# A change to a kernel

A Trainium2 kernel in raw Bass. Each change is traced through the code before it is run; then its result is given, and at the end why.

## The inputs

From the reference program:

~~~python
D_MODEL = 1024
BATCH = 1
SEQ = 1024
DEPTH = 1
GRID_W = 64
CTX_LEN = 256
EPS = 1e-6
CONV_CH = 256
CONV_WIDTH = 31
GDN_HEADS = 4
GDN_DK = 64
GDN_DV = 64
GDN_WIDTH = GDN_HEADS * GDN_DV
GDN_QKV = 2 * GDN_HEADS * GDN_DK + GDN_WIDTH
SHORT_CONV = 5
GDN_CHUNK = 64
HEAD_DIM = 64
ATTN_Q_HEADS = 8
ATTN_KV_HEADS = 2
ATTN_GROUP = ATTN_Q_HEADS // ATTN_KV_HEADS
ATTN_WIDTH = ATTN_Q_HEADS * HEAD_DIM
Q_BLOCK = 128
ROPE_THETA = 10000.0
MIX_WIDTH = CONV_CH + GDN_WIDTH + ATTN_WIDTH
N_GROUPS = 4
EXPERTS_PER_GROUP = 8
N_EXPERTS = N_GROUPS * EXPERTS_PER_GROUP
TOP_K = 2
D_EXPERT = 512
MOE_BLOCK = 128
IN_SIZES = (GDN_QKV, 2 * GDN_HEADS, 2 * GDN_HEADS,
            ATTN_KV_HEADS * HEAD_DIM, ATTN_KV_HEADS * HEAD_DIM,
            CONV_CH, CONV_CH, GDN_WIDTH, ATTN_WIDTH)
CTX_STATE_COLS = GDN_QKV + 4 * GDN_HEADS + 2 * ATTN_KV_HEADS * HEAD_DIM
D_IN = CTX_STATE_COLS + 2 * CONV_CH + GDN_WIDTH + ATTN_WIDTH
kernel_name = "hybrid_conv_deltanet_gqa_hmoe_dit"
~~~

The reference program's inputs, by name, type and shape:

~~~text
x: float32 [1, 1024, 1024]
c: float32 [1, 1024]
ctx: float32 [1, 256, 1024]
c_ctx: float32 [1024]
mod_w: float32 [1, 1024, 6144]
mod_b: float32 [1, 6144]
norm1_g: float32 [1, 1024]
norm2_g: float32 [1, 1024]
w_in: float32 [1, 1024, 2320]
conv_dw_w: float32 [1, 31, 256]
conv_dw_b: float32 [1, 256]
conv_ln_g: float32 [1, 256]
conv_ln_b: float32 [1, 256]
conv_pw_w: float32 [1, 256, 256]
conv_pw_b: float32 [1, 256]
gdn_conv_w: float32 [1, 5, 768]
gdn_a_log: float32 [1, 2, 4]
gdn_dt_bias: float32 [1, 2, 4]
gdn_norm_g: float32 [1, 64]
attn_q_norm_g: float32 [1, 64]
attn_k_norm_g: float32 [1, 64]
w_out: float32 [1, 1024, 1024]
router_group_w: float32 [1, 1024, 4]
router_group_b: float32 [1, 4]
router_expert_w: float32 [1, 1024, 32]
router_expert_b: float32 [1, 32]
expert_w_gate: float32 [1, 32, 1024, 512]
expert_w_up: float32 [1, 32, 1024, 512]
expert_w_down: float32 [1, 32, 512, 1024]
final_norm_g: float32 [1024]
~~~

## The kernel

This version passes the check below. Parts that the changes do not touch are left out, as marked.

~~~python
from contextlib import ExitStack
import concourse.bass as bass
from concourse import mybir
F32 = mybir.dt.float32
F32R = mybir.dt.float32r
I32 = mybir.dt.int32
U32 = mybir.dt.uint32
ALU = mybir.AluOpType
ACT = mybir.ActivationFunctionType
AX = mybir.AxisListType
P = 128
D = 1024
KT = D // P
L, LC = 1024, 256
NT, NCT = L // P, LC // P
# ... lines 16 to 25 left out
def constants():
# ... lines 27 to 35 left out
    row = np.repeat(np.arange(L // 64), 64).astype(np.float32)
# ... lines 37 to 47 left out
def trunk(nc, x, c, ctx_in, c_ctx, mod_w, mod_b, norm1_g, norm2_g, w_in,
# ... lines 49 to 53 left out
    with ctx:
        live = []
        def sem(name):
            live.append(nc.alloc_semaphore(name))
            return live[-1]
# ... lines 59 to 64 left out
        arena = ctx.enter_context(nc.sbuf_tensor("arena", [P, CUT], F32))
        small = ctx.enter_context(nc.sbuf_tensor("small", [P, ALL - CUT], F32))
        psum = ctx.enter_context(nc.psum_tensor("psum", [P, 8, 512], F32))
        def at(kb, *dims, dt=F32):
            n = 1
            for d in dims:
                n *= d
            o = int(kb * 256)
            v = arena[:, o:o + n] if o < CUT else small[:, o - CUT:o - CUT + n]
            if dt != F32:
                v = v.bitcast(dt)
            if len(dims) == 2:
                v = v.rearrange("p (a b) -> p a b", a=dims[0])
            elif len(dims) == 3:
                v = v.rearrange("p (a b c) -> p a b c", a=dims[0], b=dims[1])
            elif len(dims) == 4:
                v = v.rearrange("p (a b c d) -> p a b c d", a=dims[0], b=dims[1], c=dims[2])
            return v
# ... lines 83 to 108 left out
        ident = at(199.75, P)
# ... lines 110 to 114 left out
        ssq, rstd = at(o + .375, 16), at(o + .4375, 16)
        epst = at(o + .5, 1)
# ... lines 117 to 126 left out
        NX = 19 + NE + 5
        xn_dram = nc.dram_tensor("normed_rows", (L, D), F32).ap()
        y_dram = nc.dram_tensor("expert_out", (NX * P, D), F32).ap()
        gate_dram = nc.dram_tensor("gate_rows", (2, D), F32).ap()
        s_small, s_id = sem("s_small"), sem("s_id")
        s_x = [sem(f"s_x{i}") for i in range(TA)]
        s_w12, s_w12b, s_wkv, s_w3, s_modb = sem("s_w12"), sem("s_w12b"), sem("s_wkv"), sem("s_w3"), sem("s_modb")
        s_ring = [sem(f"s_ring{i}") for i in range(3)]
        s_pads, s_cs = sem("s_pads"), sem("s_cs")
        s_slice, s_modrow, s_cols, s_colv = sem("s_slice"), sem("s_modrow"), sem("s_cols"), sem("s_colv")
        s_gates = sem("s_gates")
        s_ssq, s_std, s_rstd, s_xn = sem("s_ssq"), sem("s_std"), sem("s_rstd"), sem("s_xn")
        s_pj, s_pja, s_pjd = sem("s_pj"), sem("s_pja"), sem("s_pjd")
        s_tap, s_tapt, s_tapv, s_col, s_gain, s_rope = (sem("s_" + n) for n in ("tap", "tapt", "tapv", "col", "gain", "rope"))
        s_pad2, s_sc, s_silu, s_conv = (sem("s_" + n) for n in ("pad2", "sc", "silu", "conv"))
        s_kv, s_ssk, s_stdk, s_kn = (sem("s_" + n) for n in ("kv", "ssk", "stdk", "kn"))
        s_sqp, s_ssq2, s_std2, s_rec, s_vq, s_pq = (sem("s_" + n) for n in ("sqp", "ssq2", "std2", "rec", "vq", "pq"))
        s_ones, s_mean, s_xc, s_sqc, s_var, s_lstd, s_lrec, s_ln, s_hc = (
            sem("s_" + n) for n in ("ones", "mean", "xc", "sqc", "var", "lstd", "lrec", "ln", "hc"))
# ... lines 146 to 159 left out
        s2_kt, s2_ktv, s2_ktl, s2_zo, s2_zk, s2_zero, s2_idr = (
            sem("s2_" + n) for n in ("kt", "ktv", "ktl", "zo", "zk", "zero", "idr"))
        s2_t, s2_qt, s2_a, s2_nm, s2_row, s2_rowv = (sem("s2_" + n) for n in ("t", "qt", "a", "nm", "row", "rowv"))
        s2_hi, s2_qs, s2_hi2, s2_qs2 = sem("s2_hi"), sem("s2_qs"), sem("s2_hi2"), sem("s2_qs2")
        s2_zrow, s2_fill, s2_pw = sem("s2_zrow"), sem("s2_fill"), sem("s2_pw")
        s2_st, s2_exp, s2_pv, s2_first, s2_add, s2_den, s2_rec, s2_o = (
            sem("s2_" + n) for n in ("st", "exp", "pv", "first", "add", "den", "rec", "o"))
        s2_part = sem("s2_part")
        s2_pwm, s2_out, s2_ev = sem("s2_pwm"), sem("s2_out"), sem("s2_ev")
# ... lines 169 to 200 left out
        def evac_jobs(eng, me, n0, n1):
            for n in range(n0, n1):
# ... lines 203 to 210 left out
                if kind == "xT":
                    a0, na = GROUPS[i]
                    w = 1 if i == 0 else 0
                    dst, src = hT[:, j, a0 * P:(a0 + na) * P], b[:, 0:na * P]
                    if e == "A":
                        nc.scalar.activation(dst, src, ACT.Identity, bias=colB1[:, j, w:w + 1],
                                             scale=colA1[:, j, w:w + 1]).then_inc(done, 1)
# ... lines 218 to 231 left out
                if kind == "qkv":
                    t0, nt = CHUNKS[j]
                    o = 2 + t0 + (4 if j else 0)
                    dst, src = qkvT[:, i, o:o + nt], b[:, 0:nt]
                elif kind == "kv":
                    nc.scalar.activation(ab[:, i, :], b[:, 0:16], ACT.Copy)
                    dst, src = kvtok[:, i, :], b[:, 16:272]
# ... lines 239 to 241 left out
                elif kind == "q":
# ... lines 243 to 245 left out
                    dst, src = qtok[:, i, :], b
                if e == "A":
                    nc.scalar.activation(dst, src, ACT.Copy).then_inc(done, 1)
                else:
                    nc.vector.tensor_copy(dst, src).then_inc(done, 1)
# ... lines 251 to 286 left out
        def split_queries(eng, e, n, hi, split, before_):
            hh, h = divmod(n, QH)
            src, dst = qn[:, hh * 4:hh * 4 + 4, h, :], q_hl[n % 4]
            if n >= 4:
                eng.wait_ge(s2_row, n - 3)
            e.tensor_copy(dst[:, :, 0:64], src).then_inc(hi, 1)
            eng.wait_ge(hi, before_ + 1)
            e.tensor_tensor(dst[:, :, 64:128], src, dst[:, :, 0:64], ALU.subtract).then_inc(split, 1)
# ... lines 295 to 345 left out
        def _(sp):
            sp.dma_start(ident, cst[:, 0:P]).then_inc(s_id, 16)
# ... lines 348 to 395 left out
        def _(pool):
            nc.gpsimd.memset(eps_h[:, 0:1], EPS)
            nc.gpsimd.memset(eps_h[:, 1:2], 64 * EPS)
            nc.gpsimd.memset(epst, EPS).then_inc(s_pads, 1)
# ... lines 400 to 437 left out
        def _(act):
# ... lines 439 to 441 left out
            for a in range(TA):
# ... lines 443 to 445 left out
                nc.scalar.activation(at(194.75, D), xin[:, a, :], ACT.Square,
                                     accum_out=ssq[:, a:a + 1]).then_inc(s_ssq, 1)
                if a in (1, 5, 9):
# ... lines 449 to 451 left out
                    nc.scalar.activation(rstd[:, a0:a0 + na], ssq[:, a0:a0 + na], ACT.Sqrt, bias=epst,
                                         scale=1.0 / D).then_inc(s_std, 1)
# ... lines 454 to 467 left out
            nc.scalar.activation(idr, ident, ACT.Copy).then_inc(s2_idr, 1)
            act.wait_ge(s_ssk, 1)
            nc.scalar.activation(ssh[:, 64:84], ssh[:, 64:84], ACT.Sqrt, bias=eps_h[:, 0:1], scale=1.0 / HD).then_inc(s_stdk, 1)
# ... lines 471 to 476 left out
            for t in range(NT):
# ... lines 478 to 480 left out
                nc.scalar.activation(v, v, ACT.Sqrt, bias=eps_h[:, 1:2], scale=1.0).then_inc(s_std2, 1)
                if t == 0:
                    for hh in range(2):
                        act.wait_ge(s_var, hh + 1)
                        nc.scalar.activation(lstd[hh], psum[:, 2 * hh, :], ACT.Sqrt, bias=eps_h[:, 0:1]).then_inc(s_lstd, 1)
# ... lines 486 to 488 left out
            for m in range(2):
                nc.scalar.activation(cacc[:, m], cacc[:, m], ACT.Silu,
                                     bias=ccol[:, 2, m:m + 1], scale=ccol[:, 1, m:m + 1]).then_inc(s_hc, 1)
# ... lines 492 to 501 left out
        def _(dve):
# ... lines 503 to 528 left out
            for g, (a0, na) in enumerate(GROUPS):
                dve.wait_ge(s_std, g + 1)
                nc.vector.reciprocal(rstd[:, a0:a0 + na], rstd[:, a0:a0 + na]).then_inc(s_rstd, 1)
                dve.wait_ge(s_rstd, g + 1)
                for a in range(a0, a0 + na):
                    nc.vector.tensor_scalar(xin[:, a, :], xin[:, a, :], rstd[:, a:a + 1], None, ALU.mult).then_inc(s_xn, 1)
# ... lines 535 to 588 left out
            def layer_norm(hh):
                dve.wait_ge(s_lstd, hh + 1)
                nc.vector.reciprocal(lstd[hh], lstd[hh]).then_inc(s_lrec, 1)
# ... lines 592 to 623 left out
            for t in range(NT):
# ... lines 625 to 632 left out
                nc.vector.reciprocal(rsh[:, 8 * t:8 * t + 8], ssh[:, 8 * t:8 * t + 8]).then_inc(s_rec, 1)
# ... lines 634 to 654 left out
        def _(pe):
# ... lines 656 to 663 left out
            def mod_columns(g):
# ... lines 665 to 669 left out
                for h in {0: (0, 1), 1: (1,), 2: (0,)}[g]:
                    for k in range(KT):
                        o = (h * KT + k) * 2
                        row = modrow[0:2, h * D:(h + 1) * D]
                        cols = row[:, k * P:(k + 1) * P] if g == 0 else row[:, k::KT]
# ... lines 675 to 782 left out
        def _(sp):
            sp.dma_start(wpw, conv_pw_w.rearrange("a (k p) n -> p (a k) n", p=P)).then_inc(s2_pw, 16)
            sp.wait_ge(s2_zrow, 1)
            sp.dma_start(y_dram.rearrange("(p b) (a n) -> p (b a) n", p=P, n=256),
                         zrow.unsqueeze(1).broadcast_to([P, NX * D // 256, 256])).then_inc(s2_fill, 16)
            sp.wait_ge(s2_pw, 16)
            sp.wait_ge(s2_fill, 16)
        @b2.gpsimd
        def _(pool):
            nc.gpsimd.memset(zrow, 0.0).then_inc(s2_zrow, 1)
            for p in range(PAIRS):
                for j in range(3, KTL):
                    for b in range(2):
                        k = 2 * (KTL - 3) * p + 2 * (j - 3) + b
                        pool.wait_ge(s2_exp, order2(p, j, b) + 1)
                        if j == 3:
                            pool.wait_ge(s2_first, 2 * p + b + 1)
                        else:
                            pool.wait_ge(s2_add, k - 1)
                        nc.gpsimd.tensor_tensor(acc[:, p % 2, b], acc[:, p % 2, b], pT[:, order2(p, j, b) % 8], ALU.add
                                                ).then_inc(s2_add, 1)
                    if p + 2 < PAIRS and j in (4, 6):
                        n = heads_of(p + 2)[j == 6]
                        split_queries(pool, nc.gpsimd, n, s2_hi2, s2_qs2, n - SPLIT_DVE)
        @b2.vector
        def _(dve):
# ... lines 809 to 818 left out
            def inverse(p, half_):
# ... lines 820 to 824 left out
                nc.vector.reciprocal(inv[:, c_], psum[:, MISC, c_]).then_inc(s2_rec, 1)
# ... lines 826 to 848 left out
        def _(act):
# ... lines 850 to 864 left out
            for p in range(PAIRS):
                more = p + 1 < PAIRS
                for jj in range(KTL // 2):
# ... lines 868 to 880 left out
                    if p < 4 and jj == 4:
                        m, hh = p % 2, p // 2
                        act.wait_ge(s2_pwm, p + 1)
                        nc.scalar.activation(convT[:, m, hh * 512:(hh + 1) * 512], psum[:, MISC, :], ACT.Identity,
                                             bias=ccol[:, 3, m:m + 1]).then_inc(s2_out, 1)
# ... lines 886 to 1018 left out
        def sems(names):
            return (sem("s3_" + n) for n in names.split())
        s3_cst, s3_row, s3_one, s3_clear = sems("cst row one clear")
# ... lines 1022 to 1027 left out
        s3_low = [sem("s3_low0"), sem("s3_low1")]
        s3_sys, s3_base, s3_back, s3_inv = ([sem(f"s3_{n}{g}") for g in range(2)] for n in ("sys", "base", "back", "inv"))
# ... lines 1030 to 1038 left out
        def half(c_):
# ... lines 1040 to 1158 left out
        def _(act):
# ... lines 1160 to 1177 left out
            nc.scalar.activation(gy, gy, ACT.Ln, bias=1.0).then_inc(s3_abs, 1)
# ... lines 1179 to 1183 left out
            nc.scalar.activation(v[:, :, 1], v[:, :, 1], ACT.Sqrt, bias=e2[:, 0:1], scale=1.0).then_inc(s3_stdn, 1)
# ... lines 1185 to 1194 left out
            def decayed(t):
# ... lines 1196 to 1198 left out
                nc.scalar.activation(decay[:, t % 2], decay[:, t % 2], ACT.Exp, scale=-1.0).then_inc(s3_D, 1)
# ... lines 1200 to 1213 left out
            def merged(t, level):
                act.wait_ge(s3_WT, 2 * t + 1 + level)
                for c_ in range(2):
                    last = nc.scalar.activation(WT_[half(c_), t % 2], bank(4 * (t % 2) + c_)[half(c_)], ACT.Copy)
                last.then_inc(s3_WTv, 1)
            def corner(t):
                act.wait_ge(s3_R32, t + 1)
                for c_ in range(2):
                    r = slice(64 * c_ + 32, 64 * c_ + 64)
                    last = nc.scalar.activation(X_all[r, t, 4:8, 0:32], bank(4 * (t % 2) + 2 + c_)[r, 4:8, 0:32], ACT.Copy)
                last.then_inc(s3_T1, 1)
            def outputs(t):
# ... lines 1226 to 1229 left out
                for c_ in range(2):
                    last = nc.scalar.activation(wT_all[:, t, :, half(c_)], bank(b0 + c_)[:, 0:4], ACT.Copy)
# ... lines 1232 to 1246 left out
        def _(dve):
# ... lines 1248 to 1331 left out
            chain(nc.vector.reciprocal(ssn, ssn))
# ... lines 1333 to 1351 left out
            def inverse(t):
                b0 = 4 * (t % 2)
                dve.wait_ge(s3_RT, t + 1)
                for c_ in range(2):
                    r = half(c_)
# ... lines 1357 to 1359 left out
                for c_ in range(2):
                    r = half(c_)
                    last = nc.vector.tensor_tensor(X_all[r, t], X_all[r, t], bank(b0 + 2 + c_)[r], ALU.add)
                last.then_inc(s3_X, 1)
            def corner(t):
                dve.wait_ge(s3_R32, t + 1)
                for c_ in range(2):
                    r = slice(64 * c_, 64 * c_ + 32)
                    last = nc.vector.tensor_copy(XT_all[r, t, 0:4, 32:64], bank(4 * (t % 2) + 2 + c_)[r, 0:4, 32:64])
                last.then_inc(s3_T0, 1)
            def outputs(t):
                dve.wait_ge(s3_u, t + 1)
                for c_ in range(2):
                    r = half(c_)
# ... lines 1374 to 1382 left out
        def _(pe):
            for t in range(TA):
# ... lines 1385 to 1388 left out
                for m in range(4):
                    last = nc.tensor.transpose(psum[:, 2 * t % 4, m * P:(m + 1) * P], qkvT[:, m, o:o + P], ident)
                last.then_inc(s3_tr, 1)
                for m in range(2):
                    last = nc.tensor.transpose(psum[:, (2 * t + 1) % 4, m * P:(m + 1) * P], qkvT[:, 4 + m, o:o + P], ident)
# ... lines 1394 to 1401 left out
            for c_ in range(2):
                r = half(c_)
                for d in range(2):
                    last = nc.tensor.matmul(psum[half(d), 5 + 2 * c_, 256:256 + TA * NH].rearrange("p (t h) -> p t h", h=NH),
                                            onesf[r, 0:64], gx[r, :, d], start=True, stop=True)
            last.then_inc(s3_pre, 1)
            def transposed(t):
# ... lines 1409 to 1414 left out
                for a in range(2 if lat(t) else 1):
                    for m in range(2):
                        v = tok[:, t, 1 - a].rearrange("p h d -> p (h d)")[:, m * P:(m + 1) * P]
                        i = 2 * a + m
                        nc.tensor.transpose(psum[:, 0, i * P:(i + 1) * P], v, ident)
                pe.wait_ge(s3_kb, t + 1)
                for i in range(4):
                    last = nc.tensor.transpose(psum[:, 1, i * P:(i + 1) * P],
                                               kb[:, 2 * i:2 * i + 2].rearrange("p h n -> p (h n)"), ident)
# ... lines 1424 to 1430 left out
            def gram(t):
# ... lines 1432 to 1435 left out
                for d in range(2):
                    for hh in range(2):
                        for c_ in range(2):
                            for hp in range(2):
                                k_, b_ = kT[half(hp), hh, half(c_)], bT[half(hp), 2 * d + hh, half(c_)]
                                lhs, rhs = (b_, k_) if d == 0 else (k_, b_)
                                n = 2 * d + hh
                                last = nc.tensor.matmul(psum[half(c_), 2 + hp, n * HD:(n + 1) * HD], lhs, rhs,
# ... lines 1444 to 1452 left out
                for hh in range(2):
                    for c_ in range(2):
                        for hp in range(2):
                            last = nc.tensor.matmul(psum[half(c_), 4 + hp, hh * HD:(hh + 1) * HD],
                                                    kT[half(hp), hh, half(c_)], kT[half(hp), 2 + hh, half(c_)],
# ... lines 1458 to 1466 left out
            def blocks(b, t, lhs, rhs, which=range(8)):
                for a in which:
                    for c_ in range(2):
                        r = half(c_)
# ... lines 1471 to 1504 left out
            def outputs(t):
# ... lines 1506 to 1511 left out
                for d in range(2):
                    for h in range(NH):
                        for c_ in range(2):
                            r = half(c_)
                            last = nc.tensor.matmul(psum[half(d), b0 + c_, h * HD:(h + 1) * HD], kvb[r, d, h, 0:64],
                                                    inverse_t(d, h, r), start=True, stop=True)
                last.then_inc(s3_w, 1)
                if lat(t):
                    pe.wait_ge(s3_qg, t + 1 - NCT)
                    for h in range(NH):
                        o = 256 + h % 2 * P
                        last = nc.tensor.transpose(psum[:, b0 + h // 2, o:o + P], qg[:, h].rearrange("p d n -> p (d n)"), ident)
                    last.then_inc(s3_qgt, 1)
                for d in range(2):
                    for h in range(NH):
                        for c_ in range(2):
                            r = half(c_)
# ... lines 1529 to 1542 left out
        third.close()
# ... lines 1544 to 1547 left out
        x1 = at(65, NT, D)
# ... lines 1549 to 1554 left out
        fourth = ExitStack()
        b4 = fourth.enter_context(nc.Block())
        def sems4(names):
            return (sem("s4_" + n) for n in names.split())
# ... lines 1559 to 1561 left out
        s4_v, s4_oss, s4_std, s4_y, s4_yt, s4_yv, s4_mm, s4_ev, s4_res = sems4("v oss std y yt yv mm ev res")
        s4_ssq, s4_rms, s4_rrms, s4_xn = sems4("ssq rms rrms xn")
        @b4.sync
        def _(sp):
            for k in range(KT):
                sp.dma_start(wo[k], w_out[0, k * P:(k + 1) * P, :]).then_inc(s4_wo, 16)
            sp.wait_ge(s4_o, 2 * 16)
            sp.wait_ge(s4_S, 2 * STEPS)
            sp.dma_start(gate1, drow(gate_dram[0:1, :])).then_inc(s4_g1, 16)
            sp.dma_start(xr, x.rearrange("a (t p) n -> p (a t) n", p=P)).then_inc(s4_x, 16)
        @b4.gpsimd
        def _(pool):
            nc.gpsimd.memset(S_, 0.0).then_inc(s4_zero, 1)
            for i in range(STEPS):
                for d in range(2):
                    t, c_ = chunk_of(i, d)
                    r = slice(64 * c_, 64 * c_ + 64)
                    rd = slice(64 * d, 64 * d + 64)
                    n = 2 * i + d
                    if n:
                        pool.wait_ge(s4_kd, n)
                    if i >= 2:
                        pool.wait_ge(s4_up, 2 * (i - 2) + d + 1)
                        if d == 0:
                            pool.wait_ge(s4_up, 2 * (i - 2) + 2)
                    nc.gpsimd.tensor_tensor(kd[r, i % 2], tok[r, t, 1], heads(ekd[r, t, d]), ALU.mult).then_inc(s4_kd, 1)
                if i:
                    pool.wait_ge(s4_S, 2 * i)
                else:
                    pool.wait_ge(s4_zero, 1)
                pool.wait_ge(s4_kd, 2 * i + 2)
                for d in range(2):
                    t, c_ = chunk_of(i, d)
                    rd = slice(64 * d, 64 * d + 64)
                    if d:
                        pool.wait_ge(s4_Sg, 2 * i + 1)
                    nc.gpsimd.tensor_tensor(Sg[rd], S_[rd, i % 2], heads(glb[rd, c_, t]), ALU.mult).then_inc(s4_Sg, 1)
        @b4.scalar
        def _(act):
            for i in range(4, STEPS):
                for d in range(2):
                    t, c_ = chunk_of(i, d)
                    r = slice(64 * c_, 64 * c_ + 64)
                    n = 2 * (i - 4) + d
                    act.wait_ge(s4_o1, n + 1)
                    if n >= 4:
                        act.wait_ge(s4_o, n - 2 if d == 0 else n - 3)
                    nc.scalar.activation(o1s[r, i % 2].rearrange("p h n -> p (h n)"), psum[r, 4 + d, 0:256], ACT.Copy
                                         ).then_inc(s4_o1c, 1)
            act.wait_ge(s4_oss, 1)
            nc.scalar.activation(oss, oss, ACT.Sqrt, bias=epst, scale=1.0 / HD).then_inc(s4_std, 1)
            for n in range(4):
                m, hh = divmod(n, 2)
                act.wait_ge(s4_yt, n + 1)
                nc.scalar.activation(gdnT[:, m, hh * 512:(hh + 1) * 512], psum[:, n, :], ACT.Copy).then_inc(s4_yv, 1)
            for t in range(NT):
                act.wait_ge(s4_res, 2 * t + 2)
                if t:
                    act.wait_ge(s4_ssq, t)
                nc.scalar.activation(psum[:, 0:2, :].rearrange("p a n -> p (a n)"), x1[:, t], ACT.Square,
                                     accum_out=ssq[:, t:t + 1]).then_inc(s4_ssq, 1)
                act.wait_ge(s4_ssq, t + 1)
                nc.scalar.activation(rstd[:, t:t + 1], ssq[:, t:t + 1], ACT.Sqrt, bias=epst, scale=1.0 / D
                                     ).then_inc(s4_rms, 1)
        @b4.vector
        def _(dve):
# ... lines 1628 to 1631 left out
            for i in range(STEPS):
                for d in range(2):
                    t, c_ = chunk_of(i, d)
                    r = slice(64 * c_, 64 * c_ + 64)
# ... lines 1636 to 1643 left out
                for d in range(2):
                    t, c_ = chunk_of(i, d)
                    rd = slice(64 * d, 64 * d + 64)
# ... lines 1647 to 1655 left out
                if i >= 4:
                    for d in range(2):
                        t, c_ = chunk_of(i, d)
                        r = slice(64 * c_, 64 * c_ + 64)
# ... lines 1660 to 1670 left out
            chain(nc.vector.reciprocal(oss, oss))
# ... lines 1672 to 1677 left out
            def normalise(t):
                dve.wait_ge(s4_rms, t + 1)
                nc.vector.reciprocal(rstd[:, t:t + 1], rstd[:, t:t + 1]).then_inc(s4_rrms, 1)
# ... lines 1681 to 1683 left out
                nc.vector.tensor_scalar(xn[t], x1[:, t], rstd[:, t:t + 1], None, ALU.mult).then_inc(s4_xn, 1)
            for n in range(2 * NT):
                t, hh = divmod(n, 2)
                cols = slice(hh * 512, (hh + 1) * 512)
                dve.wait_ge(s4_mm, n + 1)
                nc.vector.tensor_tensor(x1[:, t, cols], psum[:, 4 + n % 4, :], gate1[:, cols], ALU.mult).then_inc(s4_ev, 1)
                dve.wait_ge(s4_ev, n + 1)
                nc.vector.tensor_tensor(x1[:, t, cols], x1[:, t, cols], xr[:, t, cols], ALU.add).then_inc(s4_res, 1)
# ... lines 1692 to 1695 left out
        def _(pe):
            pe.wait_ge(s4_zero, 1)
            for i in range(STEPS):
                for d in range(2):
                    t, c_ = chunk_of(i, d)
                    r, rd = slice(64 * c_, 64 * c_ + 64), slice(64 * d, 64 * d + 64)
# ... lines 1702 to 1708 left out
                if i >= 4:
                    for d in range(2):
                        t, c_ = chunk_of(i, d)
                        r, rd = slice(64 * c_, 64 * c_ + 64), slice(64 * d, 64 * d + 64)
# ... lines 1713 to 1718 left out
                for d in range(2):
                    t, c_ = chunk_of(i, d)
                    r, rd = slice(64 * c_, 64 * c_ + 64), slice(64 * d, 64 * d + 64)
# ... lines 1722 to 1729 left out
                if i >= 4:
                    for d in range(2):
                        t, c_ = chunk_of(i, d)
                        r = slice(64 * c_, 64 * c_ + 64)
# ... lines 1734 to 1753 left out
            for n in range(4):
                m, hh = divmod(n, 2)
                for t in range(4):
                    last = nc.tensor.transpose(psum[:, n, t * P:(t + 1) * P],
                                               otok[:, hh * 4 + t, 2 * m:2 * m + 2].rearrange("p h n -> p (h n)"), ident)
# ... lines 1759 to 1765 left out
        fourth.close()
# ... lines 1767 to 1781 left out
        NS = len(STEPS6)
        SHARED = {s for s in range(1, NS) if STEPS6[s] == STEPS6[s - 1]}
# ... lines 1784 to 1805 left out
        before = at(172, NT + 1, NE)
# ... lines 1807 to 1821 left out
        slot1, slot2 = at(202.75, NT, dt=I32), at(202.875, NT, dt=I32)
        exs, loop_e, loop_n = at(203, NE, dt=I32), at(203.25, NE + 1, dt=I32), at(203.5, 1, dt=I32)
        spill_e = at(203.53125, SPILL, dt=I32)
        NB = NX
        table, loop_rows, loop_mark = at(193, NB, dt=I32), at(193.5, 1, dt=I32), at(193.75, NE + 3)
# ... lines 1827 to 1834 left out
        fifth = ExitStack()
        b5 = fifth.enter_context(nc.Block())
        def sems5(names):
            return (sem("s5_" + n) for n in names.split())
# ... lines 1839 to 1841 left out
        s5_sel, s5_rank, s5_slot, s5_ord = sems5("sel rank slot ord")
# ... lines 1843 to 1848 left out
        s6_w = [sem(f"s6_w{i}") for i in range(NR)]
        s6_G, s6_U, s6_D = sem("s6_G"), sem("s6_U"), sem("s6_D")
        s6_xg, s6_col = sem("s6_xg"), sem("s6_col")
# ... lines 1852 to 1854 left out
        done6 = {"G": s6_G, "U": s6_U, "D": s6_D}
        from6 = {"G": gw, "U": uw, "D": dw}
        order6 = []
        for s in range(NS):
# ... lines 1859 to 1861 left out
        place6 = {k: (i % NR, i // NR + 1, order6[i - NR] if i >= NR else None) for i, k in enumerate(order6)}
        def last_use(s):
            return s + 1 if s + 1 in SHARED else s
        LOOP_SLOT = {"G": place6["G", NS - 1, 0], "U": place6["U", NS - 1, 0], "D": place6["D", NS - 2, 0]}
        LOOP_SLOT = {kind: (slot, max(n for s_, n, _ in place6.values() if s_ == slot))
                     for kind, (slot, _, _) in LOOP_SLOT.items()}
        LAST_SLOT = len(order6) % NR, len(order6) // NR + 1, order6[-NR]
        assert LAST_SLOT[0] not in [slot for slot, _ in LOOP_SLOT.values()]
        def expert_in(sp, kind, s, h):
            slot, n, before_ = place6[kind, s, h]
# ... lines 1872 to 1878 left out
            sp.dma_start(ring6[slot], from6[kind][:, bass.ds(ex, 1)].rearrange("p e f -> p (e f)")).then_inc(s6_w[slot], 16)
        EARLY6 = 5
        @b5.sync
        def _(sp):
            sp.dma_start(wr[:, :, 0:NG], router_group_w.rearrange("a (p k) n -> p (a k) n", p=P)).then_inc(s5_wr, 16)
            sp.dma_start(wr[:, :, NG:], router_expert_w.rearrange("a (p k) n -> p (a k) n", p=P)).then_inc(s5_wr, 16)
            sp.dma_start(rbias[:, 0:NG], drow(router_group_b)).then_inc(s5_wr, 16)
            sp.dma_start(rbias[:, NG:], drow(router_expert_b)).then_inc(s5_wr, 16)
            sp.dma_start(early, cst[:, M_EARLY * P:(M_EARLY + 1) * P]).then_inc(s5_early, 16)
            for t in range(NT):
                sp.dma_start(xn_dram[t * P:(t + 1) * P, :], xn[t]).then_inc(s5_xn, 16)
            sp.wait_ge(s5_ex, 1)
            sp.wait_ge(s5_l, 1)
            for kind, s, h in order6[:EARLY6]:
                expert_in(sp, kind, s, h)
        @b5.gpsimd
        def _(pool):
            e = nc.gpsimd
            e.memset(zer, 0.0)
            e.memset(ones5, 1.0)
            e.memset(loop_zero, 0)
            e.memset(gpad, NEG)
            f = dict(allow_small_or_imprecise_dtypes=True)
            e.iota(e_row, [[1, NE]], base=0, channel_multiplier=0, **f)
            e.iota(g_row, [[1, NG], [0, EPG]], base=0, channel_multiplier=0, **f)
            e.iota(j_row, [[P, 8]], base=0, channel_multiplier=0, **f)
            e.iota(b_row, [[1, NE]], base=0, channel_multiplier=0, **f)
            e.iota(rev_row, [[-1, NE]], base=NE - 1, channel_multiplier=0, **f)
            e.iota(rev_col, [[0, 1]], base=NE - 1, channel_multiplier=-1, **f)
            e.iota(blk_edge, [[P, NB + 1]], base=0, channel_multiplier=0, **f)
            e.iota(lane_row, [[1, P]], base=0, channel_multiplier=0, **f)
            e.iota(tok_col, [[P, NT]], base=0, channel_multiplier=1, **f)
            e.iota(e_col, [[0, 1]], base=0, channel_multiplier=1, **f).then_inc(s5_iota, 1)
            e.iota(loop_y, [[1, NE + 1]], base=LOOP_ROW // P + SPILL - 1, channel_multiplier=0, **f).then_inc(s5_iota, 1)
            pool.wait_ge(s5_iota, 2)
            e.iota(loop_y[:, 0:1], [[0, 1]], base=first_row(NS - 1) // P, channel_multiplier=0, **f).then_inc(s5_iota, 1)
        @b5.scalar
        def _(act):
            for n in range(2 * KT):
                hh, k = divmod(n, KT)
                if k % 2 == 0:
                    act.wait_ge(s5_t, n + 1)
                    nc.scalar.activation(h2T[:, hh, k], psum[:, n % 4, :], ACT.Identity, bias=colB2[:, k:k + 1],
                                         scale=colA2[:, k:k + 1]).then_inc(s5_ta, 1)
            for hh in range(2):
                act.wait_ge(s5_lt, hh + 1)
                nc.scalar.activation(lgT[0:NG + NE, hh], psum[0:NG + NE, 4 + hh, :], ACT.Copy).then_inc(s5_ltc, 1)
            act.wait_ge(s5_le, 1)
            nc.scalar.activation(gexp, gexp, ACT.Exp).then_inc(s5_exp, 1)
            act.wait_ge(s5_le, 2)
            nc.scalar.activation(e2, e2, ACT.Exp).then_inc(s5_e2, 1)
            act.wait_ge(s5_tab, 1)
            nc.scalar.activation(table, psum[:, 4, 0:NB], ACT.Copy).then_inc(s5_table, 1)
            nc.scalar.activation(wtab, psum[:, 4, NB:2 * NB], ACT.Copy)
            nc.scalar.activation(loop_w[:, 1:], psum[:, 4, 2 * NB - NL:2 * NB], ACT.Copy)
            b = NB + first_row(NS - 1) // P
            nc.scalar.activation(loop_w[:, 0:1], psum[:, 4, b:b + 1], ACT.Copy).then_inc(s5_table, 1)
        @b5.vector
        def _(dve):
# ... lines 1938 to 1993 left out
            chain(e.reciprocal(w1, wsum))
# ... lines 1995 to 2028 left out
            def wide(row):
                return row.unsqueeze(1).broadcast_to([P, NT, NE])
# ... lines 2031 to 2035 left out
            for sel, sf, slot in ((sel1, slf1, slot1), (sel2, slf2, slot2)):
                chain(e.tensor_tensor(sel, sel, pos, ALU.mult))
                chain(e.tensor_reduce(sf, sel, AX.X, ALU.add))
                e.tensor_copy(slot, sf).then_inc(s5_slot, 1)
            dve.wait_ge(s5_xn, 16 * NT)
            for n, (sf, w) in enumerate(((slf1, w1), (slf2, w2))):
# ... lines 2042 to 2059 left out
            r = STEPS6[NS - 1][0][3]
# ... lines 2061 to 2063 left out
        def _(pe):
            for n in range(2 * KT):
# ... lines 2066 to 2071 left out
                for t in range(4):
                    last = nc.tensor.transpose(psum[:, n % 4, t * P:(t + 1) * P],
                                               xn[4 * hh + t][:, k::KT], ident)
# ... lines 2075 to 2084 left out
            for t in range(NT):
                pe.wait_ge(s5_ltc, t // 4 + 1)
                last = nc.tensor.matmul(psum[:, 6, t * ne:(t + 1) * ne],
                                        lgT[0:ne, t // 4, (t % 4) * P:(t % 4 + 1) * P], ident[0:ne, 0:ne],
# ... lines 2089 to 2108 left out
        fifth.close()
        xg = at(177, D)
        xT = at(181, KT, P)
        hid, hT = at(185, FE), at(189, FT, P)
        ye = at(194.5, D)
        gate2 = at(187, 512), at(191, 512)
        sixth = ExitStack()
        b6 = sixth.enter_context(nc.Block())
# ... lines 2117 to 2122 stand in the diff
            if isinstance(b, int):
                return rows[b * P:(b + 1) * P, :]
            return rows.rearrange("(b p) n -> b p n", p=P)[bass.ds(b, 1)].rearrange("b p n -> (b p) n")
        def rows_of(s):
            return first_row(s) // P if isinstance(s, int) and s < NS else s + (LOOP_ROW // P + SPILL - NS)
        @b6.sync
        def _(sp):
            sp.wait_ge(s5_loop, 1)
            for s in range(NS):
                for kind, u in (("G", s), ("U", s), ("D", s - 1)):
                    if u >= 0 and u not in SHARED:
                        for h in range(WIDTH[u]):
                            if order6.index((kind, u, h)) >= EARLY6:
                                expert_in(sp, kind, u, h)
            n = trips(sp)
            def loop_in(kind, i, at_):
                slot = LOOP_SLOT[kind][0]
                ex = sp.value_load(loop_e[0:1, bass.ds(at_, 1)], min_val=0, max_val=NE - 1)
                sp.wait_ge(done6[kind], i + (NS if kind != "D" else NS - 1))
                sp.dma_start(ring6[slot], from6[kind][:, bass.ds(ex, 1)].rearrange("p e f -> p (e f)")
                             ).then_inc(s6_w[slot], 16)
            with sp.Fori(0, n) as i:
                loop_in("G", i, i + 1)
                loop_in("U", i, i + 1)
                loop_in("D", i, i)
            ex = sp.value_load(loop_e[0:1, bass.ds(n, 1)], min_val=0, max_val=NE - 1)
# ... lines 2149 to 2154 stand in the diff
                b = rows_of(s)
                if isinstance(b, int):
                    which = table[:, b:b + 1]
                else:
                    which = loop_rows
                    col = table[:, bass.ds(b, 1)]
                    nc.gpsimd.tensor_tensor(loop_rows, col, loop_zero, ALU.add).then_inc(s6_col, 1)
                    pool.wait_ge(s6_col, s - NS)
                    nc.gpsimd.tensor_tensor(loop_mark[:, bass.ds(s - NS, 1)], epst, epst, ALU.add)
                nc.gpsimd.indirect_dma_start(xg, None, xn_dram[:, :], bass.IndirectOffsetOnAxis(ap=which, axis=0)
                                             ).then_inc(s6_xg, 16)
            pool.wait_ge(s5_table, 1)
            pool.wait_ge(s5_xn, 16 * NT)
            rows_in(0)
            for s in range(1, NS + 1):
                pool.wait_ge(s6_X, s)
                rows_in(s)
            n = trips(pool)
            with pool.Fori(0, n) as i:
# ... lines 2174 to 2180 stand in the diff
                act.wait_ge(s6_X, s + 1)
                for k in range(4):
                    last = nc.scalar.activation(xT[:, k], psum[:, 2, k * P:(k + 1) * P], ACT.Identity,
                                                bias=colB2[:, k:k + 1], scale=colA2[:, k:k + 1])
                last.then_inc(s6_xA, 1)
            def gate(s):
                act.wait_ge(s6_G, s + 1)
                nc.scalar.activation(hid, psum[:, 0, :], ACT.Silu).then_inc(s6_sg, 1)
            def hidden(s):
                act.wait_ge(s6_H, s + 1)
                nc.scalar.activation(hT, psum[:, 6, :].rearrange("p (k n) -> p k n", k=FT), ACT.Copy).then_inc(s6_hT, 1)
            def result(s):
                act.wait_ge(s6_yD, s + 1)
                if isinstance(s, int):
                    b = first_row(s) // P
                else:
                    b = act.value_load(loop_y[0:1, bass.ds(s - (NS - 1), 1)], min_val=0, max_val=NX - 1)
                act.dma_start(row_block(y_dram, b), ye).then_inc(s6_yst, 16)
            def step(s):
                gate(s)
                tokens(s + 1)
                if not isinstance(s, int) or s:
                    result(s - 1)
                hidden(s)
            for hh in range(2):
                act.dma_start(gate2[hh], drow(gate_dram[1:2, 512 * hh:512 * hh + 512])).then_inc(s6_g2, 16)
            tokens(0)
            for s in range(NS):
                step(s)
            n = trips(act)
# ... lines 2211 to 2216 stand in the diff
            dve.wait_ge(s6_g2, 32)
            def tokens(s):
                dve.wait_ge(s6_X, s + 1)
                for k in range(4, 8):
                    last = nc.vector.tensor_scalar(xT[:, k], psum[:, 3, (k - 4) * P:(k - 3) * P],
                                                   colA2[:, k:k + 1], colB2[:, k:k + 1], ALU.mult, ALU.add)
                last.then_inc(s6_xD, 1)
            def hidden(s):
# ... lines 2225 to 2227 left out
            def result(s, stored):
                dve.wait_ge(s6_D, s + 1)
# ... lines 2230 to 2233 left out
                else:
                    w = loop_w[:, bass.ds(s - (NS - 1), 1)]
# ... lines 2236 to 2240 left out
                hidden(s)
                tokens(s + 1)
                if not isinstance(s, int) or s:
                    result(s - 1, None if isinstance(s, int) and s == 1 else (s - 1) * 16)
            tokens(0)
            for s in range(NS):
                step(s)
            n = trips(dve)
# ... lines 2249 to 2254 stand in the diff
                pe.wait_ge(s6_xg, (s + 1) * 16)
                for k in range(KT):
                    last = nc.tensor.transpose(psum[:, 2 + k // 4, (k % 4) * P:(k % 4 + 1) * P], xg[:, k::KT], ident)
                last.then_inc(s6_X, 1)
            def product(bank, lhs, ws, n, cols):
                for k in range(n):
                    for first, width, w in ws:
                        m = 32 if width == 96 else width
                        for c in range(first, first + width, m):
                            last = nc.tensor.matmul(psum[c:c + m, bank, :], lhs[:, k, c:c + m],
                                                    w.rearrange("p (k f) -> p k f", k=n)[:, k, cols],
                                                    start=k == 0, stop=k == n - 1)
                return last
            def landed(kind, s):
                ws = []
                if isinstance(s, int) and s < NS:
                    for h, (first, width, _, _) in enumerate(STEPS6[s]):
                        slot, n, _ = place6[kind, owner(s), h]
                        pe.wait_ge(s6_w[slot], 16 * n)
                        ws.append((first, width, ring6[slot]))
                else:
                    slot, n = LOOP_SLOT[kind]
                    pe.wait_ge(s6_w[slot], (s + (n + 1 - (NS if kind != "D" else NS - 1))) * 16)
                    ws.append((0, P, ring6[slot]))
                return ws
            def gate(s):
# ... lines 2281 to 2284 left out
                product(0, xT, landed("G", s), KT, slice(0, FE)).then_inc(s6_G, 1)
            def up(s):
                if not isinstance(s, int) or s:
                    pe.wait_ge(s6_h, s)
                product(1, xT, landed("U", s), KT, slice(0, FE)).then_inc(s6_U, 1)
            def down(s, ws=None):
# ... lines 2291 to 2294 left out
                for hh in range(2):
                    last = product(4 + hh, hT, ws, FT, slice(512 * hh, 512 * hh + 512))
                last.then_inc(s6_D, 1)
            def hidden(s):
# ... lines 2299 to 2301 left out
                for k in range(FT):
                    last = nc.tensor.transpose(psum[:, 6, k * P:(k + 1) * P], hid[:, k::FT], ident)
# ... lines 2304 to 2308 left out
                if before_ is not None:
                    down(before_)
                hidden(s)
            tokens(0)
            for s in range(NS):
                step(s, s - 1 if s else None)
            n = trips(pe)
            with pe.Fori(0, n) as i:
                step(i + NS, i + (NS - 1))
# ... lines 2318 to 2372 stand in the diff
        "router_group_w", "router_group_b", "router_expert_w", "router_expert_b",
        "expert_w_gate", "expert_w_up", "expert_w_down", "final_norm_g"]
def kernel(**inputs):
    import numpy as np
    import concourse.bacc as bacc
    from concourse.bass_utils import run_bass_kernel_spmd
    nc = bacc.Bacc("TRN2", target_bir_lowering=False, num_devices=1)
    arrays, args = {}, []
# ... lines 2381 to 2389 left out
~~~

## The check

Each version is built for the chip and then run in the instruction-level simulator with its race detector on. The run must end, and the outputs must be finite and agree with the reference within bounds. A version can fail by a data race, a semaphore race, a deadlock, NaN or inf, wrong values, a read of memory that it has not written, or a refusal by the build. The simulator fills memory that was never written with NaN and refuses most reads of bytes that still belong to an earlier tile.

## Change 1, to the kernel above

~~~diff
--- before.py
+++ after.py
@@ -2117,6 +2117,16 @@
         def sems6(names):
             return (sem("s6_" + n) for n in names.split())
         s6_X, s6_xA, s6_xD, s6_sg, s6_h, s6_H, s6_hT, s6_yD, s6_yst, s6_g2 = sems6("X xA xD sg h H hT yD yst g2")
+        y1, y2 = at(0, NT, D), at(32, NT, D)
+        gainF = at(101, D)
+        sq7 = at(113, D)
+        yo = at(117, NT, D)
+        rows_mark, stores_mark = at(194, 1), at(194.125, 1)
+        s7_y = [sem(f"s7_y{t}") for t in range(NT)]
+        s7_row, s7_sum, s7_pe, s7_x2, s7_ssq, s7_std, s7_rstd, s7_out, s7_st = (
+            sem("s7_" + n) for n in "row sum pe x2 ssq std rstd out st".split())
+        PE_SUMS = (1, 3, 5, 6)
+        SUM_BANK = {t: 6 * (i % 2) for i, t in enumerate(PE_SUMS)}
         def trips(eng):
             return eng.value_load(loop_n[0:1, 0:1], min_val=1, max_val=NE)
         def row_block(rows, b):
@@ -2149,6 +2159,12 @@
             slot, _, before_ = LAST_SLOT
             sp.wait_ge(done6[before_[0]], last_use(before_[1]) + 1)
             sp.dma_start(ring6[slot], dw[:, bass.ds(ex, 1)].rearrange("p e f -> p (e f)")).then_inc(s6_w[slot], 16)
+            sp.wait_ge(s6_D, n + NS)
+            sp.dma_start(gainF, final_norm_g.partition_broadcast(P)).then_inc(s7_row, 16)
+            for t in range(NT):
+                sp.wait_ge(s7_out, t + 1)
+                sp.dma_start(out[0, t * P:(t + 1) * P, :], yo[:, t]).then_inc(s7_st, 16)
+            sp.wait_ge(s7_st, 16 * NT)
         @b6.gpsimd
         def _(pool):
             def rows_in(s):
@@ -2174,7 +2190,13 @@
                 pool.wait_ge(s6_X, i + (NS + 1))
                 rows_in(i + (NS + 1))
             pool.wait_ge(s6_xg, (n + (NS + 1)) * 16)
+            nc.gpsimd.tensor_tensor(rows_mark, epst, epst, ALU.add)
             pool.wait_ge(s6_yst, (n + NS) * 16)
+            nc.gpsimd.tensor_tensor(stores_mark, epst, epst, ALU.add)
+            for t in range(NT):
+                for dst, slot in ((y1, slot1), (y2, slot2)):
+                    nc.gpsimd.indirect_dma_start(dst[:, t], None, y_dram[:, :],
+                                                 bass.IndirectOffsetOnAxis(ap=slot[:, t:t + 1], axis=0)).then_inc(s7_y[t], 16)
         @b6.scalar
         def _(act):
             def tokens(s):
@@ -2211,6 +2233,13 @@
             with act.Fori(0, n) as i:
                 step(i + NS)
             result(n + (NS - 1))
+            for t in range(NT):
+                act.wait_ge(s7_x2, t + 1)
+                if t:
+                    act.wait_ge(s7_ssq, t)
+                nc.scalar.activation(sq7, x1[:, t], ACT.Square, accum_out=ssq[:, t:t + 1]).then_inc(s7_ssq, 1)
+                act.wait_ge(s7_ssq, t + 1)
+                nc.scalar.activation(rstd[:, t:t + 1], ssq[:, t:t + 1], ACT.Sqrt, bias=epst, scale=1.0 / D).then_inc(s7_std, 1)
         @b6.vector
         def _(dve):
             dve.wait_ge(s5_table, 2)
@@ -2249,6 +2278,30 @@
             with dve.Fori(0, n) as i:
                 step(i + NS)
             result(n + (NS - 1), (n + (NS - 1)) * 16)
+            def rows_added(t):
+                if t in SUM_BANK:
+                    dve.wait_ge(s7_pe, PE_SUMS.index(t) + 1)
+                    for hh in range(2):
+                        half = x1[:, t, 512 * hh:512 * hh + 512]
+                        last = nc.vector.tensor_tensor(half, half, psum[:, SUM_BANK[t] + hh, :], ALU.add)
+                else:
+                    dve.wait_ge(s7_y[t], 32)
+                    nc.vector.tensor_tensor(x1[:, t], x1[:, t], y1[:, t], ALU.add).then_inc(s7_sum, 1)
+                    dve.wait_ge(s7_sum, len([u for u in range(t + 1) if u not in SUM_BANK]))
+                    last = nc.vector.tensor_tensor(x1[:, t], x1[:, t], y2[:, t], ALU.add)
+                last.then_inc(s7_x2, 1)
+            for t in range(NT + 1):
+                if t < NT:
+                    rows_added(t)
+                if t:
+                    u = t - 1
+                    if u == 0:
+                        dve.wait_ge(s7_row, 16)
+                    dve.wait_ge(s7_std, u + 1)
+                    nc.vector.reciprocal(rstd[:, u:u + 1], rstd[:, u:u + 1]).then_inc(s7_rstd, 1)
+                    dve.wait_ge(s7_rstd, u + 1)
+                    nc.vector.scalar_tensor_tensor(yo[:, u], x1[:, u], rstd[:, u:u + 1], gainF, ALU.mult, ALU.mult
+                                                   ).then_inc(s7_out, 1)
         @b6.tensor
         def _(pe):
             def tokens(s):
@@ -2318,55 +2371,16 @@
             slot, count, _ = LAST_SLOT
             pe.wait_ge(s6_w[slot], 16 * count)
             down(n + (NS - 1), [(0, P, ring6[slot])])
+            for i, t in enumerate(PE_SUMS):
+                pe.wait_ge(s7_y[t], 32)
+                if i >= 2:
+                    pe.wait_ge(s7_x2, PE_SUMS[i - 2] + 1)
+                for hh in range(2):
+                    cols = slice(512 * hh, 512 * hh + 512)
+                    nc.tensor.matmul(psum[:, SUM_BANK[t] + hh, :], ident, y1[:, t, cols], start=True, stop=False)
+                    last = nc.tensor.matmul(psum[:, SUM_BANK[t] + hh, :], ident, y2[:, t, cols], start=False, stop=True)
+                last.then_inc(s7_pe, 1)
         sixth.close()
-        y1, y2 = at(0, NT, D), at(32, NT, D)
-        gainF = at(101, D)
-        sq7 = at(113, D)
-        yo = at(117, NT, D)
-        seventh = ExitStack()
-        b7 = seventh.enter_context(nc.Block())
-        s7_y = [sem(f"s7_y{t}") for t in range(NT)]
-        s7_row, s7_sum, s7_x2, s7_ssq, s7_std, s7_rstd, s7_out, s7_st = (
-            sem("s7_" + n) for n in "row sum x2 ssq std rstd out st".split())
-        @b7.gpsimd
-        def _(pool):
-            for t in range(NT):
-                for dst, slot in ((y1, slot1), (y2, slot2)):
-                    nc.gpsimd.indirect_dma_start(dst[:, t], None, y_dram[:, :],
-                                                 bass.IndirectOffsetOnAxis(ap=slot[:, t:t + 1], axis=0)).then_inc(s7_y[t], 16)
-        @b7.sync
-        def _(sp):
-            sp.dma_start(gainF, final_norm_g.partition_broadcast(P)).then_inc(s7_row, 16)
-            for t in range(NT):
-                sp.wait_ge(s7_out, t + 1)
-                sp.dma_start(out[0, t * P:(t + 1) * P, :], yo[:, t]).then_inc(s7_st, 16)
-            sp.wait_ge(s7_st, 16 * NT)
-        @b7.scalar
-        def _(act):
-            for t in range(NT):
-                act.wait_ge(s7_x2, t + 1)
-                if t:
-                    act.wait_ge(s7_ssq, t)
-                nc.scalar.activation(sq7, x1[:, t], ACT.Square, accum_out=ssq[:, t:t + 1]).then_inc(s7_ssq, 1)
-                act.wait_ge(s7_ssq, t + 1)
-                nc.scalar.activation(rstd[:, t:t + 1], ssq[:, t:t + 1], ACT.Sqrt, bias=epst, scale=1.0 / D).then_inc(s7_std, 1)
-        @b7.vector
-        def _(dve):
-            dve.wait_ge(s7_row, 16)
-            for t in range(NT + 1):
-                if t < NT:
-                    dve.wait_ge(s7_y[t], 32)
-                    nc.vector.tensor_tensor(x1[:, t], x1[:, t], y1[:, t], ALU.add).then_inc(s7_sum, 1)
-                    dve.wait_ge(s7_sum, t + 1)
-                    nc.vector.tensor_tensor(x1[:, t], x1[:, t], y2[:, t], ALU.add).then_inc(s7_x2, 1)
-                if t:
-                    u = t - 1
-                    dve.wait_ge(s7_std, u + 1)
-                    nc.vector.reciprocal(rstd[:, u:u + 1], rstd[:, u:u + 1]).then_inc(s7_rstd, 1)
-                    dve.wait_ge(s7_rstd, u + 1)
-                    nc.vector.scalar_tensor_tensor(yo[:, u], x1[:, u], rstd[:, u:u + 1], gainF, ALU.mult, ALU.mult
-                                                   ).then_inc(s7_out, 1)
-        seventh.close()
 _INS = ["x", "c", "ctx", "c_ctx", "mod_w", "mod_b", "norm1_g", "norm2_g", "w_in",
         "conv_dw_w", "conv_dw_b", "conv_ln_g", "conv_ln_b", "conv_pw_w", "conv_pw_b",
         "gdn_conv_w", "gdn_a_log", "gdn_dt_bias", "gdn_norm_g", "attn_q_norm_g", "attn_k_norm_g", "w_out",
~~~

### Trace

1. Hunks in diff order.
- Names hunk: `y1`, `y2`, `gainF`, `sq7`, `yo` and the `s7_*` semaphores move ahead of block 6. New are `rows_mark`, `stores_mark`, `s7_pe`, `PE_SUMS` and `SUM_BANK`.
- SP: waits `s6_D` to `n + NS`, loads `gainF`, then does the eight output stores.
- Pool: two tiny adds around the two final waits, then 16 gathers into `y1`/`y2`.
- ACT: the Square/Sqrt loop follows the last `result`.
- DVE: `rows_added` (t in 1, 3, 5, 6 from PSUM, the rest from SBUF), then the normalisation.
- PE: identity matmuls into banks 0, 1 and 6, 7.
- The separate block 7, with its block boundary, is removed.

2. Addresses. `at(kb)` starts at kb*256 floats, so units are KiB per partition. `y1` is 0–32, `y2` 32–64, `x1` 65–97, `gainF` 101–105, `sq7` 113–117, `yo` 117–149. Block 6 has `xg` 177–181, `xT` 181–185, `hid` 185–187, `gate2` 187–189 and 191–193, `hT` 189–191, `ye` 194.5–198.5. None of these overlaps the five result buffers. The layout of `ring6` is left out. One expert matrix is 1024*512*4/128 = 16 KiB per partition, so the ring plausibly covers the ranges of `y1`, `y2`, `gainF`, `sq7` and `yo`. The removed boundary must therefore be replaced by semaphores.

3. Can the gathers overwrite weights still in use? Pool waits `s6_yst, (n + NS) * 16`. Results run from s = 0 to n+NS-1, which is n+NS stores of 16. With n = 1 that is results 0..NS, NS+1 stores, and the wait is 16*(NS+1). The last store follows `act.wait_ge(s6_yD, s + 1)`, the last DVE result follows `dve.wait_ge(s6_D, s + 1)`, and the last `s6_D` is on the final `down`. PE matmuls complete in program order by the Trainium skill's TensorE page, so every ring read precedes that increment.

4. Can a ring load still be landing? Straight steps load G and U through NS-1 and D through NS-2. In the loop, trip i loads G and U for NS+i and D for NS-1+i. The final D goes through `LAST_SLOT`. PE passes a `landed` wait or the explicit `pe.wait_ge(s6_w[slot], 16 * count)` before each product, so no load is left unread. The only surplus prefetch is `rows_in(n+NS)` into `xg`, outside the range and covered by `(n + (NS + 1)) * 16`: NS+1 straight calls plus n.

5. Is the `s6_yst` count ambiguous with several stores in flight? The skill's DMA page warns that two flights sharing a semaphore can fill each other's count. Here Pool waits for the total of all increments, which only complete stores reach. The same total makes all of `y_dram` landed before it is gathered.

6. SP side. `sp.wait_ge(s6_D, n + NS)` precedes the load of `gainF`. Downs are steps 0 to n+NS-1, total n+NS, so the value is reached exactly at the last. SP's own preceding wait concerns an earlier product and SP has already issued the final D load, so PE can get there. Closed both as a race and as a deadlock.

7. Do other engines have late work the Pool wait does not cover? The last `step` on ACT is gate, tokens(n+NS), result, hidden; the last on DVE is hidden, tokens(n+NS), result. Final results come afterwards on both strict-FIFO queues. Hidden on ACT feeds `s6_hT`, and `down` consumes `hT`. Gate's Silu read of bank 0 precedes these. The chain through `s6_yD` and `s6_yst` puts them before the gathers.

8. Markers. `rows_mark` is 4 bytes at 194 and `stores_mark` 4 bytes at 194.125. `loop_mark` ends at 193.75 + 35*4/1024 = 193.887 and `ye` starts at 194.5. `epst` has been written since the first block. Does `wtab` or `loop_w` lie at 194? `rows_mark` is issued after `s6_xg` only, so a DVE read of the weights could still be pending. The placement of both tables is in lines left out; no printed line shows an overlap. Pool reads and writes SBUF only, which is legal.

9. Gathers: two per `s7_y[t]`, 32 increments, and every consumer waits 32, the full total. `slot1` and `slot2`, at 202.75 and 202.875, were written in block 5 and nothing printed in block 6 writes there.

10. PE banks. `SUM_BANK` evaluates to {1: 0, 3: 6, 5: 0, 6: 6}; with `+ hh` this is banks 0/1, 6/7, 0/1, 6/7.
- i=0 (t=1): needs `s7_y[1]`, behind the whole chain of step 3, so old readers of banks 0 and 1 are finished.
- i=1 (t=3): the same for 6 and 7.
- i=2 (t=5): waits `s7_x2 >= 2`, which is met when DVE has finished t=1, the last reader of 0/1.
- i=3 (t=6): waits `s7_x2 >= 4`, met after t=3.
So PE never writes a bank that DVE is reading; two FIFO reads precede each `last` increment.

11. Matmul operands. `ident` is F32, [128, 128]; the moving operand is 512 columns of F32; the output is one 2 KiB bank. The first has `start=True`, the second accumulates with `start=False`, and each bank has only one open group. The result is y1+y2. A finite identity sum brings no foreign rows; `y_dram` was zero-filled and stores are finite by the old path. `ident` is alive, since `tokens` uses it in this block.

12. DVE loop. t=0: wait y[0], add, `s7_sum`=1, wait 1, add, `s7_x2`=1. t=1: wait `s7_pe` 1, two halves, x2=2. t=2: sum target 2. t=4: target 3. t=5: pe 3. t=6: pe 4. t=7: the list is 0, 2, 4, 7, target 4, and x2=8. The targets match the increments. `half` is assigned inside `rows_added`, so it is local and does not alter the outer function. Each `tensor_tensor` has one PSUM input at most, as the skill's PSUM page requires.

13. Deadlock check. DVE at t=5 waits PE, PE waits x2 of t=1, already done. DVE at t+1 normalises u=t after `s7_std` u+1; ACT needs x2 u+1, which DVE has already issued. SP's `s7_out` waits follow. The first normalisation waits `s7_row`, which SP supplies after `s6_D`. No cycle.

14. ACT tail and neighbours. Square on t waits x2, thus after the gathers, so `sq7` is free; `s7_ssq` orders reuse of `sq7` and the Sqrt. `rstd` is then changed by the reciprocal after `s7_std`, and the reciprocal is waited for before use. `yo` has one slice per u, with no reuse; DVE itself waited the last `s6_D`, so the ring range under it is idle. The last store reads `ye`, untouched by the tail.

15. Build limits. One semaphore is added (`s7_pe`); the old code already allocated the rest right after `sixth.close()` with no release between. The total is not printed. Register expressions on `n` after the loop were already used by Pool and DVE.

16. Weighing. The riskiest new access is the Pool gather into 0–64 KiB without a block boundary; `pool.wait_ge(s6_yst, (n + NS) * 16)` closes it. The bank reuse is closed by `s7_x2, PE_SUMS[i - 2] + 1`. Remaining doubt is the unseen occupant of 194 KiB and the semaphore total. The forecast is a pass.

Verdict before the run: it passes the check (chance of passing: 84 in 100).

### Result

The version passed the check.

## Why change 1 passed

A near version failed with a data race:

~~~text
RaceCondition: Single-core race (core 0)
WRITE(arena) without proper synchronization with prior op WRITE(arena) which is Pool instruction #393, but this WRITE is only synchronized with Pool instructions through #392.
Prior Instruction I-11435 :  PL TensorTensor out=[dt.float32@arena_set:R[Pool_tmp_11440][[49788, 128], [1, 1]]] in=[dt.float32@small_set+1604:[[3212, 128], [1, 1]], dt.float32@small_set+1604:[[3212, 128], [1, 1]]] op=AluOpType.add 
[cut]
~~~

From that version to this one:

~~~diff
--- before.py
+++ after.py
@@ -2122,4 +2122,5 @@
         sq7 = at(113, D)
         yo = at(117, NT, D)
+        rows_mark, stores_mark = at(194, 1), at(194.125, 1)
         s7_y = [sem(f"s7_y{t}") for t in range(NT)]
         s7_row, s7_sum, s7_pe, s7_x2, s7_ssq, s7_std, s7_rstd, s7_out, s7_st = (
@@ -2190,7 +2191,7 @@
                 rows_in(i + (NS + 1))
             pool.wait_ge(s6_xg, (n + (NS + 1)) * 16)
-            nc.gpsimd.tensor_tensor(loop_mark[:, 0:1], epst, epst, ALU.add)
+            nc.gpsimd.tensor_tensor(rows_mark, epst, epst, ALU.add)
             pool.wait_ge(s6_yst, (n + NS) * 16)
-            nc.gpsimd.tensor_tensor(loop_mark[:, 1:2], epst, epst, ALU.add)
+            nc.gpsimd.tensor_tensor(stores_mark, epst, epst, ALU.add)
             for t in range(NT):
                 for dst, slot in ((y1, slot1), (y2, slot2)):
~~~

The easiest break was in the two Pool adds placed around the final waits. In the near version they wrote `loop_mark[:, 0:1]` and `loop_mark[:, 1:2]`.

Inside the loop, `rows_in(i + (NS + 1))` makes `s - NS` equal to i + 1. `loop_mark[:, bass.ds(s - NS, 1)]` therefore writes column 1 on the first trip. That add has no `then_inc`. In that trip the wait on `s6_col` covers only the `loop_rows` add issued before it.

The message names such a Pool add as the prior write: its output is register-addressed in `arena` and both inputs are one tensor. It says the later write was synchronized only through #392, while the prior one is #393. The later write is cut; it is likely the column 1 marker, because the loop never writes column 0.

The deciding rule comes from the message: two writes to the same bytes need a synchronized order, and here Pool issue order did not count as one.

`rows_mark, stores_mark = at(194, 1), at(194.125, 1)` removes the shared bytes. `loop_mark` has NE + 3 = 35 floats from 193.75 KiB, so it ends near 193.887. The markers are 128 bytes apart. The gathers remain behind `pool.wait_ge(s6_yst, (n + NS) * 16)`.

On a chip. No chip run of this version is shown, and a pass in the simulator leaves that open.

The trace in hindsight. The forecast was right. Step 8 holds the deciding fact: `loop_mark` ends at 193.887, below both markers. It used that figure to ask about foreign tables, and did not note that the loop's marker add carries no increment, so sharing a column would race.

Steps 3 to 7 correctly close the gathers and the `gainF` load, and step 10 the bank reuse. 

Step 2 guessed the `ring6` range. Steps 8 and 15 left open `wtab`, `loop_w` and the semaphore total, whose lines are left out; the pass settles, for the build and the simulator, that none of them fails.

To carry over. When a marker write is added after a loop on Pool, check whether a loop write without an increment touches the same column at any trip's index; the checker here wanted more than issue order between the two writes.
